# A change to a kernel

A Trainium2 kernel in Tile. Each change is traced through the code before it is run; then its result is given, and at the end why.

## The inputs

From the reference program:

~~~python
D_MODEL = 1024
BATCH = 1
SEQ = 1024
DEPTH = 1
CHUNK = 64
M_HEADS = 4
M_HEAD_DIM = D_MODEL // M_HEADS
M_WIDTH = M_HEADS * M_HEAD_DIM
CONV_K = 4
SGU_BLOCK = 128
SGU_GROUPS = 4
SGU_WIDTH = D_MODEL
SGU_GROUP_DIM = SGU_WIDTH // SGU_GROUPS
D_FF = 2816
PROJ_SIZES = (M_WIDTH, M_WIDTH, M_WIDTH, M_WIDTH, M_HEADS, M_HEADS, 2 * SGU_WIDTH, D_MODEL, D_MODEL)
N_PROJ = 4 * M_WIDTH + 2 * M_HEADS + 2 * SGU_WIDTH + 2 * D_MODEL
RMS_EPS = 1e-6
LN_EPS = 1e-5
kernel_name = "hybrid_mlstm_sgu_macaron_block"
_drawn_inputs = setup_inputs
def setup_inputs(seed: int = 0) -> dict:
    key = jax.random.key(seed)
    ks = jax.random.split(key, 20)
    L = DEPTH
    def nrm(k, shape, scale):
        return jax.random.normal(k, shape, jnp.float32) * scale
    return {
        'x': nrm(ks[0], (BATCH, SEQ, D_MODEL), 1.0),
        'ffn1_norm_g': 1.0 + nrm(ks[1], (L, D_MODEL), 0.05),
        'ffn1_w_in': nrm(ks[2], (L, D_MODEL, 2 * D_FF), D_MODEL ** -0.5),
        'ffn1_w_out': nrm(ks[3], (L, D_FF, D_MODEL), D_FF ** -0.5),
        'mix_norm_g': 1.0 + nrm(ks[4], (L, D_MODEL), 0.05),
        'w_mix_in': nrm(ks[5], (L, D_MODEL, N_PROJ), D_MODEL ** -0.5),
        'mlstm_conv_w': nrm(ks[6], (L, CONV_K, 2 * M_WIDTH), CONV_K ** -0.5),
        'mlstm_conv_b': nrm(ks[7], (L, 2 * M_WIDTH), 0.01),
        'mlstm_b_igate': nrm(ks[8], (L, M_HEADS), 0.1),
        'mlstm_b_fgate': jnp.linspace(3.0, 6.0, M_HEADS, dtype=jnp.float32) + nrm(ks[9], (L, M_HEADS), 0.1),
        'mlstm_head_norm_g': 1.0 + nrm(ks[10], (L, M_WIDTH), 0.05),
        'sgu_norm_g': 1.0 + nrm(ks[11], (L, SGU_WIDTH), 0.05),
        'sgu_norm_b': nrm(ks[12], (L, SGU_WIDTH), 0.01),
        'sgu_w_s': nrm(ks[13], (L, SGU_GROUPS, SGU_BLOCK, SGU_BLOCK), SGU_BLOCK ** -0.5),
        'sgu_b_s': 1.0 + nrm(ks[14], (L, SGU_GROUPS, SGU_BLOCK), 0.1),
        'w_mix_out': nrm(ks[15], (L, D_MODEL, D_MODEL), D_MODEL ** -0.5),
        'ffn2_norm_g': 1.0 + nrm(ks[16], (L, D_MODEL), 0.05),
        'ffn2_w_in': nrm(ks[17], (L, D_MODEL, 2 * D_FF), D_MODEL ** -0.5),
        'ffn2_w_out': nrm(ks[18], (L, D_FF, D_MODEL), D_FF ** -0.5),
        'final_norm_g': 1.0 + nrm(ks[19], (D_MODEL,), 0.05),
    }
def setup_inputs(seed=0):
    import zlib
    import numpy as np
    out = dict(_drawn_inputs(seed))
    spreads = {}
    factors = {'mlstm_conv_b': 8.0,
     'mlstm_b_igate': 64.0,
     'mlstm_head_norm_g': 4.565,
     'sgu_norm_g': 4.238,
     'sgu_norm_b': 31.478,
     'ffn2_norm_g': 3.236,
     'sgu_b_s': 2.774}
    for name, (base, spread) in spreads.items():
        noise = np.random.default_rng([zlib.crc32(name.encode()), seed]).standard_normal(out[name].shape)
        drawn = base * np.exp(spread * noise) if base else spread * noise
        out[name] = __import__('jax').numpy.asarray(drawn.astype(out[name].dtype))
    for name, factor in factors.items():
        out[name] = (out[name] * factor).astype(out[name].dtype)
    return out
~~~

## The kernel

This version passes the check below. Parts that the changes do not touch are left out, as marked.

~~~python
from contextlib import ExitStack
import concourse.bass as bass
import concourse.tile as tile
from concourse import mybir
from concourse.masks import make_identity
from concourse._compat import with_exitstack
F32 = mybir.dt.float32
F32R = mybir.dt.float32r
AF = mybir.ActivationFunctionType
ALU = mybir.AluOpType
P = 128
S = 1024
D = 1024
# ... lines 14 to 20 stand in the diff
NC = NH // CK
RMS_EPS = 1e-6
LN_EPS = 1e-5
@with_exitstack
def block_body(ctx, tc, x, ffn1_norm_g, ffn1_w_in, ffn1_w_out, mix_norm_g, w_mix_in, mlstm_conv_w,
               mlstm_conv_b, mlstm_b_igate, mlstm_b_fgate, mlstm_head_norm_g, sgu_norm_g, sgu_norm_b,
               sgu_w_s, sgu_b_s, w_mix_out, ffn2_norm_g, ffn2_w_in, ffn2_w_out, final_norm_g, out):
    nc = tc.nc
    V, A, PE, G = nc.vector, nc.scalar, nc.tensor, nc.gpsimd
    x = x[0]
# ... lines 31 to 39 stand in the diff
        for tag, b in bufs.items():
            psum[tag] = stack.enter_context(
                tc.tile_pool(name=f"{tag}{n}", bufs=b, space=bass.MemoryType.PSUM, reuse_waits="tile"))
# ... lines 43 to 58 stand in the diff
    warm = cst.tile([P, 1], F32, name="warm")
    G.memset(warm, 1.0)
    A.activation(out=warm, in_=warm, func=AF.Sqrt)
    ident = cst.tile([P, P], F32, name="ident")
    make_identity(nc, ident)
    ones = cst.tile([P, P], F32, name="ones")
    G.memset(ones, 1.0)
    rows = t512()[:, 0:P]
    at = 0
    col = {}
    for nm, src in (("g1", ffn1_norm_g), ("gm", mix_norm_g), ("g2", ffn2_norm_g), ("hg", mlstm_head_norm_g),
                    ("sg", sgu_norm_g), ("sb", sgu_norm_b), ("cb", mlstm_conv_b)):
        n = src.shape[-1] // P
        nc.sync.dma_start(out=rows[at:at + n, :], in_=src[0].rearrange("(a p) -> a p", p=P))
        col[nm] = at
        at += n
    for j in range(4):
        nc.sync.dma_start(out=rows[at:at + 16, :], in_=mlstm_conv_w[0, j].rearrange("(a p) -> a p", p=P))
        col["cw%d" % j] = at
        at += 16
    pt = psm()
    PE.transpose(out=pt[:, 0:P], in_=rows, identity=ident)
    par = cst.tile([P, P], F32, name="par")
# ... lines 82 to 88 stand in the diff
        raw = rawp.tile([P, n, nc_], F32, tag="raw", name="raw")
        rs = slice(ks[0] * P, (ks[0] + n) * P)
        nc.sync.dma_start(out=raw[:, 0:n, 0:2 * P],
                          in_=w_rows[rs, c0:c0 + 2 * P].rearrange("(k p) c -> p k c", p=P))
# ... lines 93 to 103 stand in the diff
        if todo:
            todo.pop(0)()
    def feature_pair(w_rows, c0, act, tag, kgroups=((0, 1, 2, 3), (4, 5, 6, 7)), ready=None, ts=slice(0, NH)):
        banks = [None, None]
        last = kgroups[-1][-1]
        first = kgroups[0][0]
        for ks in kgroups:
            w = ready.pop(0) if ready else load_unit(w_rows, ks, c0)
            for j in range(2):
                if banks[j] is None:
                    banks[j] = bank(tag)[:, ts]
                for i, k in enumerate(ks):
                    for pi, (a, b) in enumerate(PROD):
                        PE.matmul(out=banks[j], lhsT=w[:, a, i, j * P:(j + 1) * P], rhs=act[k][:, b, ts],
                                  start=(k == first and pi == 0), stop=(k == last and pi == 2))
        return banks
    def token_pair(w_rows, c0, act):
        banks = [None, None]
        for u, ks in enumerate(((0, 1, 2, 3), (4, 5, 6, 7))):
            w = load_unit(w_rows, ks, c0)
            for t in range(4):
                if banks[t // 2] is None:
                    banks[t // 2] = bank("mm")
                o = banks[t // 2][:, (t % 2) * 2 * P:(t % 2 + 1) * 2 * P]
                for i, k in enumerate(ks):
                    for pi, (a, b) in enumerate(PROD):
                        PE.matmul(out=o, lhsT=act[k][:, b, t * P:(t + 1) * P], rhs=w[:, a, i, :],
                                  start=(t % 2 == 0 and k == 0 and pi == 0),
                                  stop=(t % 2 == 1 and k == 7 and pi == 2), skip_group_check=True)
        return banks
    def token_pair_wide(w_rows, c0, extra, act):
        ws = [load_unit(w_rows, ks, c0, extra) for ks in ((0, 1, 2), (3, 4, 5), (6, 7))]
# ... lines 136 to 145 left out
    def split(src, dst):
        A.copy(out=dst[:, 0, :], in_=src)
        V.tensor_tensor(out=dst[:, 1, :], in0=src, in1=dst[:, 0, :].bitcast(F32), op=ALU.subtract)
    def newton(v, r, pool, n):
        t = pool.tile([P, n], F32, tag=f"nw{n}", name="nw")
        V.tensor_tensor(out=t, in0=r, in1=r, op=ALU.mult)
        V.tensor_tensor(out=t, in0=t, in1=v, op=ALU.mult)
        V.tensor_scalar(out=t, in0=t, scalar1=-0.5, scalar2=1.5, op0=ALU.mult, op1=ALU.add)
        V.tensor_tensor(out=r, in0=r, in1=t, op=ALU.mult)
    def split2(src, dst):
        A.copy(out=dst[:, 0], in_=src)
        V.tensor_tensor(out=dst[:, 1], in0=src, in1=dst[:, 0].bitcast(F32), op=ALU.subtract)
    class Stats:
        def __init__(self, n=4):
            self.acc, self.n = None, n
        def add(self, src):
            if self.acc is None:
                self.acc = sp.tile([P, NH], F32, tag="acc", name="acc", bufs=1)[:, 0:self.n * P]
                A.activation(out=self.acc, in_=src, func=AF.Square)
            else:
                sq = t512()[:, 0:self.n * P]
                A.activation(out=sq, in_=src, func=AF.Square)
                V.tensor_tensor(out=self.acc, in0=self.acc, in1=sq, op=ALU.add)
        def rstd(self):
            ps, n = psm(), self.n
            for t in range(n):
                PE.matmul(out=ps[:, t:t + 1], lhsT=self.acc[:, t * P:(t + 1) * P], rhs=ones[:, 0:1],
                          start=(t == 0), stop=(t == n - 1), skip_group_check=True)
            v = sp.tile([P, n], F32, tag=f"var{n}", name="var")
            V.tensor_scalar(out=v, in0=ps[:, 0:n], scalar1=1.0 / D, scalar2=RMS_EPS, op0=ALU.mult, op1=ALU.add)
            r = sp.tile([P, n], F32, tag=f"rstd{n}", name="rstd")
            A.activation(out=r, in_=v, func=AF.Sqrt)
            V.reciprocal(out=r, in_=r)
            newton(v, r, sp, n)
            return r
        def bcast(self):
            r = self.rstd()
            dg = t512()
            for t in range(4):
                V.tensor_scalar(out=dg[:, t * P:(t + 1) * P], in0=ident, scalar1=r[:, t:t + 1], scalar2=None,
# ... lines 186 to 192 stand in the diff
        res = [bigp.tile([P, 2, NH], F32R, tag="big", name="xn") for _ in range(KT)]
        def one(d):
            src = srcs[d]() if callable(srcs[d]) else srcs[d]
            t = t512()
            V.scalar_tensor_tensor(out=t, in0=src, scalar=pc(gname, d), in1=bc, op0=ALU.mult, op1=ALU.mult)
            split(t, res[d])
        for d in range(KT):
            if later:
                todo.append(lambda d=d: one(d))
# ... lines 202 to 272 stand in the diff
        Mp = pool("Mp", 8)
        qp = pool("qp", 1)
        xrp = pool("xrp", 2)
        prp = pool("prp", 2)
# ... lines 277 to 282 stand in the diff
        G.memset(v.bitcast(F32), 0.0)
        G.memset(v.bitcast(F32)[:, 0, :, HD:HD + 1], 1.0)
        halo = c1.tile([P, 16, 3], F32, name="halo")
        G.memset(halo, 0.0)
        Cst = [c1.tile([P, 2, HD + 2], F32, name=f"C{h}") for h in range(HEADS)]
        def gates(gT):
            f = gT[:, :, 4:8]
            sm = lambda n: ss.tile([P, NC, 4], F32, tag=n, name=n)
            u, z, z2, hh, mn = sm("u"), sm("z"), sm("z2"), sm("hh"), sm("mn")
            V.scalar_tensor_tensor(out=u, in0=f, scalar=-1.0, in1=f, op0=ALU.mult, op1=ALU.max)
            A.activation(out=u, in_=u, func=AF.Exp, scale=-1.0)
            V.tensor_scalar(out=z, in0=u, scalar1=2.0, scalar2=None, op0=ALU.add)
            V.reciprocal(out=z, in_=z)
            V.tensor_tensor(out=z, in0=z, in1=u, op=ALU.mult)
            V.tensor_tensor(out=z2, in0=z, in1=z, op=ALU.mult)
            V.tensor_scalar(out=hh, in0=z2, scalar1=1.0 / 13.0, scalar2=None, op0=ALU.mult)
            for n in (11.0, 9.0, 7.0, 5.0, 3.0):
                V.scalar_tensor_tensor(out=hh, in0=hh, scalar=1.0 / n, in1=z2, op0=ALU.add, op1=ALU.mult)
            V.scalar_tensor_tensor(out=hh, in0=hh, scalar=1.0, in1=z, op0=ALU.add, op1=ALU.mult)
            V.tensor_scalar(out=mn, in0=f, scalar1=0.0, scalar2=None, op0=ALU.min)
            V.scalar_tensor_tensor(out=mn, in0=hh, scalar=-2.0, in1=mn, op0=ALU.mult, op1=ALU.add)
            pl = psm()
            for c in range(NC):
                PE.transpose(out=pl[0:4, c * P:(c + 1) * P], in_=mn[:, c, :], identity=ident)
            lf = t512()
            A.copy(out=lf[0:4, :], in_=pl[0:4, :])
            pi_ = psm()
            for c in range(NC):
                PE.transpose(out=pi_[0:4, c * P:(c + 1) * P], in_=gT[:, c, 0:4], identity=ident)
            bl = t512()
# ... lines 313 to 350 left out
        def rsqrt(v, n, eps, scale=1.0):
            a = ss.tile([P, n], F32, tag=f"rs{n}", name="rs")
# ... lines 353 to 358 left out
        def sgu_v(xn):
            gz = [bigp.tile([P, D], F32, tag="big", name="gz") for _ in range(4)]
            stt = ss.tile([P, 4, 4, 6], F32, tag="stt", name="stt", bufs=1)
            gT = ss.tile([P, NC, 8], F32, tag="gT", name="gT")
            for c in range(4):
# ... lines 364 to 367 left out
                for t in range(4):
                    if c == 0:
                        V.tensor_tensor(out=gT[:, t, :], in0=b[t][:, 2 * P:2 * P + 8], in1=bif, op=ALU.add)
                        src = b[t][:, 0:2 * P]
                    else:
                        src = b[t // 2][:, (t % 2) * 2 * P:(t % 2 + 1) * 2 * P]
                    dst = gz[t][:, c * 2 * P:(c + 1) * 2 * P]
# ... lines 375 to 386 left out
        def sgu_mix(gz):
            Ms = []
            for ct in range(KT):
                ps = psm()
# ... lines 391 to 426 left out
        def mlstm(h, half, q, k, v, gt):
            rd, tk = gt
            bc = mbp.tile([P, 2, NH], F32, tag="mbc", name="mbc")
# ... lines 430 to 509 left out
            rs = rsqrt(vr, NC, LN_EPS)
# ... lines 511 to 515 left out
        def fillers(h, xn, Ms):
            Gt = []
            b = feature_pair(wmi, CO + h * HD, xn, "mm")
            for j in range(2):
                g = gp.tile([P, NH], F32, tag="G", name="G")
                A.activation(out=g, in_=b[j], func=AF.Sigmoid)
                Gt.append(g)
            for cb, fn in ((CGM, AF.Sigmoid), (CU, AF.Gelu), (CGS, AF.Sigmoid)):
                b = feature_pair(wmi, cb + h * HD, xn, "mm")
                for j in range(2):
                    t = t512()
                    A.activation(out=t, in_=b[j], func=fn)
                    dst = Gt[j] if cb == CGM else Ms[2 * h + j]
                    V.tensor_tensor(out=dst, in0=dst, in1=t, op=ALU.mult)
            return Gt
        def merge(h, num, Gt, Ms):
            for j in range(2):
                ph = psm()
                for c in range(NC):
                    PE.transpose(out=ph[:, c * P:(c + 1) * P], in_=num[:, c, j * P:(j + 1) * P], identity=ident)
                t = t512()
                V.scalar_tensor_tensor(out=t, in0=ph, scalar=pc("hg", 2 * h + j), in1=Gt[j], op0=ALU.mult, op1=ALU.mult)
                V.tensor_tensor(out=Ms[2 * h + j], in0=Ms[2 * h + j], in1=t, op=ALU.add)
        def mix_out(half, Ms):
            mh = []
            for ct in range(KT):
                mt = bigp.tile([P, 2, NH], F32R, tag="big", name="mh")
                split(Ms[ct], mt)
                mh.append(mt)
            st = Stats()
            for d in range(0, KT, 2):
# ... lines 547 to 572 stand in the diff
                num = mlstm(h, half, *cur, gt)
                Gt = fillers(h, xn, Ms)
                merge(h, num, Gt, Ms)
                if h + 1 < HEADS:
                    cur = qkv(h + 1, xn)
                if h == 0:
# ... lines 579 to 612 stand in the diff
                A.activation(out=r, in_=v, func=AF.Sqrt)
# ... lines 614 to 707 stand in the diff
_OUTS = [((1, 1024, 1024), 'float32')]
def kernel(**inputs):
    import numpy as _np
    import concourse.bacc as _bacc
    import concourse.tile as _tile
    from concourse import mybir as _mybir
    from concourse.bass_utils import run_bass_kernel_spmd as _run
    nc = _bacc.Bacc("TRN2", target_bir_lowering=False, num_devices=1)
    arrays, args = {}, []
    for name in _INS:
        a = _np.ascontiguousarray(inputs[name])
        arrays[f"in_{name}_dram"] = a
        args.append(nc.dram_tensor(f"in_{name}_dram", a.shape, _mybir.dt.from_np(a.dtype), kind="ExternalInput").ap())
    for i, (shape, dtype) in enumerate(_OUTS):
        args.append(nc.dram_tensor(f"out_{i}_dram", shape, _mybir.dt.from_np(_np.dtype(dtype)), kind="ExternalOutput").ap())
# ... lines 723 to 726 left out
~~~

## The check

Each version is built for the chip and then run in the instruction-level simulator with its race detector on. The run must end, and the outputs must be finite and agree with the reference within bounds. A version can fail by a data race, a semaphore race, a deadlock, NaN or inf, wrong values, a read of memory that it has not written, or a refusal by the build. The simulator fills memory that was never written with NaN and refuses most reads of bytes that still belong to an earlier tile. Tile gives a tile its slot at its first write; tiles of one tag take their slots in the order in which the code first writes them, while other ready work may be reordered; a deadlock over slots is found when the kernel is built.

## Change 1, to the kernel above

~~~diff
--- before.py
+++ after.py
@@ -14,7 +14,9 @@
 NH = 512
 KT = D // P
 DFF = 2816
-BLOCKS = [(0, 8), (8, 8), (16, 6)]
+NF = DFF // P
+BLOCKS = [(0, 3), (3, 3), (6, 3), (9, 3), (12, 3), (15, 3), (18, 2), (20, 2)]
+AHEAD = 5
 HEADS = 4
 HD = 256
 CK = 128
@@ -31,9 +33,8 @@
     out = out[0]
     cst = ctx.enter_context(tc.tile_pool(name="cst", bufs=1))
     rawp = ctx.enter_context(tc.tile_pool(name="rawp", bufs=3))
-    wp = ctx.enter_context(tc.tile_pool(name="wp", bufs=3))
     bigp = ctx.enter_context(tc.tile_pool(name="bigp", bufs=16))
-    tp = ctx.enter_context(tc.tile_pool(name="tp", bufs=5))
+    tps = []
     sp = ctx.enter_context(tc.tile_pool(name="sp", bufs=2))
     psum = {}
     def open_psum(stack, n, **bufs):
@@ -43,16 +44,21 @@
     def bank(tag):
         return psum[tag].tile([P, NH], F32, tag=tag, name=tag)
     f1 = ExitStack()
-    open_psum(f1, 1, mm=3, po=3, ml=2)
+    def open_temps(stack, n, bufs):
+        tps.append(stack.enter_context(tc.tile_pool(name=f"tp{n}", bufs=bufs, reuse_waits="tile")))
+    open_temps(f1, 1, 4)
+    open_psum(f1, 1, mm=6, ml=2)
     def t512():
-        return tp.tile([P, NH], F32, tag="t512", name="t512")
+        return tps[-1].tile([P, NH], F32, tag="t512", name="t512")
     def psm():
         return bank("ml")
     def load_tokens(h):
         ts = []
-        for t in range(4):
-            xt = bigp.tile([P, D], F32, tag="big", name="xtok")
-            nc.sync.dma_start(out=xt, in_=x[h * NH + t * P:h * NH + (t + 1) * P, :])
+        xv = x[h * NH:(h + 1) * NH, :].rearrange("(t p) d -> p t d", p=P)
+        for i in range(4):
+            xt = bigp.tile([P, 4, 2, P], F32, tag="big", name="xtok")
+            for j in range(2):
+                nc.sync.dma_start(out=xt[:, :, j, :], in_=xv[:, :, (4 * j + i) * P:(4 * j + i + 1) * P])
             ts.append(xt)
         return ts
     tok = [load_tokens(0), None]
@@ -82,7 +88,7 @@
     V.tensor_copy(out=par, in_=pt[:, 0:P])
     def pc(nm, i):
         return par[:, col[nm] + i:col[nm] + i + 1]
-    xd = [[tc.dram_tile([P, KT, NH], F32, name=f"xd{s}{h}") for h in range(2)] for s in range(2)]
+    xd = [[[tc.dram_tile([P, NH], F32, name=f"xd{s}{h}{d}") for d in range(KT)] for h in range(2)] for s in range(3)]
     def load_unit(w_rows, ks, c0, extra=None):
         n = len(ks)
         nc_ = 2 * P if extra is None else 2 * P + extra[1]
@@ -93,11 +99,12 @@
         if extra is not None:
             nc.sync.dma_start(out=raw[:, 0:n, 2 * P:nc_],
                               in_=w_rows[rs, extra[0]:extra[0] + extra[1]].rearrange("(k p) c -> p k c", p=P))
-        w = wp.tile([P, 2, n, nc_], F32R, tag="w", name="w")
+        w = wpool[0].tile([P, 2, n, nc_], F32R, tag="w", name="w")
         A.copy(out=w[:, 0, 0:n, :], in_=raw[:, 0:n, :])
         V.tensor_tensor(out=w[:, 1, 0:n, :], in0=raw[:, 0:n, :], in1=w[:, 0, 0:n, :].bitcast(F32),
                         op=ALU.subtract)
         return w
+    wpool = [None]
     PROD = ((0, 0), (0, 1), (1, 0))
     todo = []
     def spread():
@@ -186,7 +193,7 @@
                                 op0=ALU.mult)
             ps = psm()
             PE.matmul(out=ps, lhsT=ones, rhs=dg, start=True, stop=True)
-            bc = sp.tile([P, NH], F32, tag="bc", name="bc", bufs=1)
+            bc = sp.tile([P, NH], F32, tag="bc", name="bc", bufs=2)
             A.copy(out=bc, in_=ps)
             return bc
     def normed(srcs, gname, bc, later=False):
@@ -202,71 +209,191 @@
             else:
                 one(d)
         return res
-    def ffn_in(w_in, f0, xn, hp, ready=None):
-        gb = feature_pair(w_in, f0 * P, xn, "mm", ready=ready)
-        sg = []
-        for j in range(2):
-            t = t512()
-            A.activation(out=t, in_=gb[j], func=AF.Silu)
-            sg.append(t)
-        ub = feature_pair(w_in, DFF + f0 * P, xn, "mm")
-        hs = []
-        for j in range(2):
-            hf = t512()
-            V.tensor_tensor(out=hf, in0=sg[j], in1=ub[j], op=ALU.mult)
-            h = hp.tile([P, 2, NH], F32R, tag="h", name="h")
-            split(hf, h)
-            hs.append(h)
-        return hs
-    def ffn(w_in, w_out, xn, xs, hp, final, hooks={}, ready=None, parts=1):
-        for bi, (f0, n) in enumerate(BLOCKS):
-            hs = []
-            for f in range(f0, f0 + n, 2):
-                hs += ffn_in(w_in, f, xn, hp, ready if f == 0 else None)
+    def evens(src):
+        return src[:, :, 0, :], src[:, :, 1, :]
+    class Ffn:
+        def __init__(self, stack, n, w_in, w_out):
+            pool = lambda nm, b: stack.enter_context(tc.tile_pool(name=nm + n, bufs=b, reuse_waits="tile"))
+            self.tx, self.hp, self.wp, self.sp_ = pool("tx", 12), pool("hp", 8), pool("fw", 4), pool("fs", 3)
+            self.cp = pool("cp", 6)
+            self.w_in, self.w_out = w_in, w_out
+            self.B = {}
+            self.early = {}
+        def c512(self):
+            return self.cp.tile([P, NH], F32, tag="c", name="c")
+        def raw(self, f, d, both):
+            r = rawp.tile([P, 4, 2, P], F32, tag="raw", name="raw")
+            rs = slice(d * NH, (d + 1) * NH)
+            for j in range(2 if both else 1):
+                nc.sync.dma_start(out=r[:, :, j, :], in_=self.w_in[rs, j * DFF + f * P:j * DFF + (f + 1) * P]
+                                  .rearrange("(k p) c -> p k c", p=P))
+            return r
+        def unit(self, src, n=4):
+            w = self.wp.tile([P, 2, n, P], F32R, tag="fw", name="fw")
+            A.copy(out=w[:, 0], in_=src)
+            V.tensor_tensor(out=w[:, 1], in0=src, in1=w[:, 0].bitcast(F32), op=ALU.subtract)
+            return w
+        def prod(self, bank, w, b, start, stop):
+            for i in range(4):
+                for pi, (x, y) in enumerate(PROD):
+                    PE.matmul(out=bank, lhsT=w[:, x, i, :], rhs=self.B[b][i][:, y, :],
+                              start=(start and i == 0 and pi == 0), stop=(stop and i == 3 and pi == 2),
+                              skip_group_check=True)
+        def combine(self, a, b, op):
+            s = self.sp_.tile([P, 4, P], F32, tag="s", name="s")
+            V.tensor_tensor(out=s, in0=a, in1=b, op=op)
+            return s
+        def first_product(self, f):
+            e = self.hp.tile([P, 2, NH], F32, tag="h", name="early")
+            r1, r2 = self.raw(f, 0, False), self.raw(f, 1, False)
+            w1, w2 = self.unit(r1[:, :, 0, :]), self.unit(r2[:, :, 0, :])
+            a = bank("mm")
+            self.prod(a, w1, "11", True, False)
+            A.copy(out=e[:, 0, :], in_=a)
+            self.prod(a, w2, "21", False, True)
+            A.activation(out=e[:, 1, :], in_=a, func=AF.Silu)
+            self.early[f] = e
+        def group(self, f):
+            r1, r2 = self.raw(f, 0, True), self.raw(f, 1, True)
+            a11, a21 = evens(r1)
+            a12, a22 = evens(r2)
+            e = self.early.pop(f, None)
+            if e is None:
+                w = self.unit(a11)
+                a = bank("mm")
+                self.prod(a, w, "11", True, False)
+                p1 = self.c512()
+                A.copy(out=p1, in_=a)
+            else:
+                p1 = e[:, 0, :]
+            s1 = self.combine(a21, a22, ALU.add)
+            s2 = self.combine(s1, a11, ALU.subtract)
+            w = self.unit(s2)
+            b = bank("mm")
+            self.prod(b, w, "t2", True, True)
+            u2 = self.c512()
+            V.tensor_tensor(out=u2, in0=b, in1=p1, op=ALU.add)
+            if e is None:
+                w = self.unit(a12)
+                self.prod(a, w, "21", False, True)
+                sg1 = self.c512()
+                A.activation(out=sg1, in_=a, func=AF.Silu)
+            else:
+                sg1 = e[:, 1, :]
+            yield
+            s3 = self.combine(a11, a21, ALU.subtract)
+            w = self.unit(s3)
+            b = bank("mm")
+            self.prod(b, w, "t3", True, True)
+            u3 = self.c512()
+            V.tensor_tensor(out=u3, in0=b, in1=u2, op=ALU.add)
+            w = self.unit(s1)
+            d = bank("mm")
+            self.prod(d, w, "t1", True, False)
+            c22 = self.c512()
+            V.tensor_tensor(out=c22, in0=d, in1=u3, op=ALU.add)
+            w = self.unit(a22)
+            b = bank("mm")
+            self.prod(b, w, "t4", True, True)
+            V.tensor_tensor(out=u3, in0=b, in1=u3, op=ALU.add)
+            h1 = self.hp.tile([P, 2, NH], F32R, tag="h", name="h")
+            V.tensor_tensor(out=u3, in0=u3, in1=sg1, op=ALU.mult)
+            split(u3, h1)
+            s4 = self.combine(a12, s2, ALU.subtract)
+            w = self.unit(s4)
+            self.prod(d, w, "22", False, True)
+            V.tensor_tensor(out=u2, in0=d, in1=u2, op=ALU.add)
+            A.activation(out=u2, in_=u2, func=AF.Silu)
+            h2 = self.hp.tile([P, 2, NH], F32R, tag="h", name="h")
+            V.tensor_tensor(out=c22, in0=c22, in1=u2, op=ALU.mult)
+            split(c22, h2)
+            self.hs.append((h1, h2))
+            yield
+        def down(self, f0, n, hs, src, dst):
+            for d in range(0, KT, 2):
+                raw = rawp.tile([P, n, 2 * P], F32, tag="raw", name="raw")
+                nc.sync.dma_start(out=raw, in_=self.w_out[f0 * P:(f0 + n) * P, d * P:(d + 2) * P]
+                                  .rearrange("(k p) c -> p k c", p=P))
+                for j in range(2):
+                    w = self.unit(raw[:, :, j * P:(j + 1) * P], n)
+                    for t in range(2):
+                        xt = self.c512()
+                        G.dma_start(out=xt, in_=src[t][d + j])
+                        o = self.down_mm(w, n, [h[t] for h in hs], slice(0, NH))
+                        V.scalar_tensor_tensor(out=xt, in0=o, scalar=0.5, in1=xt, op0=ALU.mult, op1=ALU.add)
+                        G.dma_start(out=dst[t][d + j], in_=xt)
                 spread()
-                spread()
-            if bi in hooks:
-                hooks[bi]()
-            last = bi == len(BLOCKS) - 1
-            np_ = parts if last else 1
-            kg = tuple(tuple(range(a, min(a + 4, n))) for a in range(0, n, 4))
-            for part in range(np_):
-                ts = slice(part * NH // np_, (part + 1) * NH // np_)
-                for d in range(0, KT, 2):
-                    ob = feature_pair(w_out[f0 * P:(f0 + n) * P, :], d * P, hs, "po", kg, ts=ts)
+        def down_mm(self, w, n, hs, ts):
+            o = bank("mm")[:, ts]
+            for i in range(n):
+                for pi, (x, y) in enumerate(PROD):
+                    PE.matmul(out=o, lhsT=w[:, x, i, :], rhs=hs[i][:, y, ts], start=(i == 0 and pi == 0),
+                              stop=(i == n - 1 and pi == 2))
+            return o
+        def last(self, f0, n, hs, src, final, parts, hook):
+            ws = []
+            for d in range(0, KT, 2):
+                raw = rawp.tile([P, n, 2 * P], F32, tag="raw", name="raw")
+                nc.sync.dma_start(out=raw, in_=self.w_out[f0 * P:(f0 + n) * P, d * P:(d + 2) * P]
+                                  .rearrange("(k p) c -> p k c", p=P))
+                for j in range(2):
+                    w = self.tx.tile([P, 2, n, P], F32R, tag="tx", name="wl")
+                    A.copy(out=w[:, 0], in_=raw[:, :, j * P:(j + 1) * P])
+                    V.tensor_tensor(out=w[:, 1], in0=raw[:, :, j * P:(j + 1) * P], in1=w[:, 0].bitcast(F32),
+                                    op=ALU.subtract)
+                    ws.append(w)
+            for t in range(2):
+                xl = []
+                for part in range(parts[t]):
+                    ts = slice(part * NH // parts[t], (part + 1) * NH // parts[t])
+                    for d in range(KT):
+                        if part == 0:
+                            if d % 2 == 0:
+                                xl.append(self.tx.tile([P, 2, NH], F32, tag="tx", name="xl"))
+                            G.dma_start(out=xl[-1][:, d % 2, :], in_=src[t][d])
+                        o = self.down_mm(ws[d], n, [h[t] for h in hs], ts)
+                        xt = xl[d // 2][:, d % 2, ts]
+                        V.scalar_tensor_tensor(out=xt, in0=o, scalar=0.5, in1=xt, op0=ALU.mult, op1=ALU.add)
+                        final(t, d, part, xt)
+                        spread()
+                hook(t, [xl[d // 2][:, d % 2, :] for d in range(KT)])
+        def run(self, src, final, parts, hook):
+            self.hs = []
+            blocks = list(BLOCKS)
+            pend = None
+            for bi, (f0, n) in enumerate(blocks):
+                for f in range(f0, f0 + n):
+                    g = self.group(f)
+                    next(g)
+                    if pend is not None:
+                        self.down(*pend)
+                        pend = None
+                    next(g)
                     spread()
-                    for j in range(2):
-                        xt = xs[d + j][:, ts]
-                        V.scalar_tensor_tensor(out=xt, in0=ob[j], scalar=0.5, in1=xt, op0=ALU.mult, op1=ALU.add)
-                        if last:
-                            final(d + j, part, xt)
+                hs, self.hs = self.hs, []
+                if bi < len(blocks) - 1:
+                    pend = (f0, n, hs, src if bi == 0 else xd[2], xd[2])
+                else:
+                    self.last(f0, n, hs, xd[2], final, parts, hook)
+        def operands(self, i, get):
+            b12, b22, b11, b21 = get(0, i, 1), get(1, i, 1), get(0, i, 0), get(1, i, 0)
+            def put(key, src):
+                pool, tag = (self.tx, "tx") if key in ("t1", "t2", "t3") else (bigp, "big")
+                t = pool.tile([P, 2, NH], F32R, tag=tag, name="b")
+                split(src, t)
+                self.B.setdefault(key, []).append(t)
+            t3 = self.c512()
+            V.tensor_tensor(out=t3, in0=b22, in1=b12, op=ALU.subtract)
+            put("t3", t3)
+            V.tensor_tensor(out=b12, in0=b12, in1=b11, op=ALU.subtract)
+            put("t1", b12)
+            V.tensor_tensor(out=t3, in0=b22, in1=b12, op=ALU.subtract)
+            put("t2", t3)
+            V.tensor_tensor(out=b21, in0=b21, in1=t3, op=ALU.subtract)
+            put("22", b22)
+            put("t4", b21)
     wmi = w_mix_in[0]
     CQ, CK_, CV, CO, CI, CU, CZV, CGM, CGS = 0, 1024, 2048, 3072, 4096, 4104, 5128, 6152, 7176
-    wsT = cst.tile([P, 4, P], F32, name="wsT")
-    t1 = cst.tile([P, KT, P], F32, name="t1")
-    future = cst.tile([P, P], F32, name="future")
-    bif = cst.tile([P, 8], F32, name="bif")
-    nc.sync.dma_start(out=bif[:, 0:4], in_=mlstm_b_igate[0].partition_broadcast(P))
-    nc.sync.dma_start(out=bif[:, 4:8], in_=mlstm_b_fgate[0].partition_broadcast(P))
-    def setup():
-        wraw = t512()
-        nc.sync.dma_start(out=wraw.rearrange("p (g s) -> p g s", g=4), in_=sgu_w_s[0].rearrange("g t s -> t g s"))
-        ps = psm()
-        for g in range(4):
-            PE.transpose(out=ps[:, g * P:(g + 1) * P], in_=wraw[:, g * P:(g + 1) * P], identity=ident)
-        V.tensor_copy(out=wsT.rearrange("p g t -> p (g t)"), in_=ps)
-        G.memset(wsT[64:P, :, 0:64], 0.0)
-        bsb = t512()
-        nc.sync.dma_start(out=bsb, in_=sgu_b_s[0].rearrange("g t -> (g t)").partition_broadcast(P))
-        ps = psm()
-        PE.matmul(out=ps, lhsT=ones, rhs=wsT.rearrange("p g t -> p (g t)"), start=True, stop=True)
-        for ct in range(KT):
-            g = ct // 2
-            V.scalar_tensor_tensor(out=t1[:, ct, :], in0=ps[:, g * P:(g + 1) * P], scalar=pc("sb", ct),
-                                   in1=bsb[:, g * P:(g + 1) * P], op0=ALU.mult, op1=ALU.add)
-        G.memset(future, 0.0)
-        G.affine_select(out=future, in_=future, compare_op=ALU.is_ge, fill=1e30, base=0, pattern=[[1, P]],
-                        channel_multiplier=-1)
     def mix(mx, xnm):
         pool = lambda n, b: mx.enter_context(tc.tile_pool(name=n, bufs=b, reuse_waits="tile"))
         c1 = pool("mc", 1)
@@ -277,6 +404,32 @@
         mbp = pool("mbp", 1)
         gp = pool("gp", 2)
         ss = pool("ss", 1)
+        wpool[0] = pool("wp", 3)
+        wsT = c1.tile([P, 4, P], F32, name="wsT")
+        t1 = c1.tile([P, KT, P], F32, name="t1")
+        future = c1.tile([P, P], F32, name="future")
+        bif = c1.tile([P, 8], F32, name="bif")
+        nc.sync.dma_start(out=bif[:, 0:4], in_=mlstm_b_igate[0].partition_broadcast(P))
+        nc.sync.dma_start(out=bif[:, 4:8], in_=mlstm_b_fgate[0].partition_broadcast(P))
+        def setup():
+            wraw = t512()
+            nc.sync.dma_start(out=wraw.rearrange("p (g s) -> p g s", g=4), in_=sgu_w_s[0].rearrange("g t s -> t g s"))
+            ps = psm()
+            for g in range(4):
+                PE.transpose(out=ps[:, g * P:(g + 1) * P], in_=wraw[:, g * P:(g + 1) * P], identity=ident)
+            V.tensor_copy(out=wsT.rearrange("p g t -> p (g t)"), in_=ps)
+            G.memset(wsT[64:P, :, 0:64], 0.0)
+            bsb = t512()
+            nc.sync.dma_start(out=bsb, in_=sgu_b_s[0].rearrange("g t -> (g t)").partition_broadcast(P))
+            ps = psm()
+            PE.matmul(out=ps, lhsT=ones, rhs=wsT.rearrange("p g t -> p (g t)"), start=True, stop=True)
+            for ct in range(KT):
+                g = ct // 2
+                V.scalar_tensor_tensor(out=t1[:, ct, :], in0=ps[:, g * P:(g + 1) * P], scalar=pc("sb", ct),
+                                       in1=bsb[:, g * P:(g + 1) * P], op0=ALU.mult, op1=ALU.add)
+            G.memset(future, 0.0)
+            G.affine_select(out=future, in_=future, compare_op=ALU.is_ge, fill=1e30, base=0, pattern=[[1, P]],
+                            channel_multiplier=-1)
         mcar = c1.tile([4, 1], F32, name="mcar")
         G.memset(mcar, 0.0)
         v = c1.tile([P, 2, NC, HD + 2], F32R, name="v")
@@ -547,26 +700,28 @@
                 b = feature_pair(w_mix_out[0], d * P, mh, "po")
                 for j in range(2):
                     xr = xrp.tile([P, NH], F32, tag="xr", name="xr")
-                    nc.sync.dma_start(out=xr, in_=xd[0][half][:, d + j, :])
+                    nc.sync.dma_start(out=xr, in_=xd[0][half][d + j])
                     V.tensor_tensor(out=xr, in0=b[j], in1=xr, op=ALU.add)
-                    nc.sync.dma_start(out=xd[1][half][:, d + j, :], in_=xr)
+                    nc.sync.dma_start(out=xd[1][half][d + j], in_=xr)
                     st.add(xr)
             return st.bcast()
         def reload(dram):
             def ld(d):
                 t = xrp.tile([P, NH], F32, tag="xr", name="xr")
-                nc.sync.dma_start(out=t, in_=dram[:, d, :])
+                nc.sync.dma_start(out=t, in_=dram[d])
                 return t
             return [lambda d=d: ld(d) for d in range(KT)]
         xn2 = [None, None]
+        bcs = []
         prev = None
         for half in range(2):
             xn = xnm[half]
             if half == 0:
+                setup()
                 gz, gt = sgu_v(xn)
             cur = qkv(0, xn)
             if half == 1:
-                bc2 = mix_out(0, prev)
+                bcs.append(mix_out(0, prev))
                 gz, gt = sgu_v(xn)
             Ms = sgu_mix(gz)
             for h in range(HEADS):
@@ -579,34 +734,26 @@
                     if half == 0:
                         xnm[1] = normed(reload(xd[0][1]), "gm", xnm[1])
                     else:
-                        xn2[0] = normed(reload(xd[1][0]), "g2", bc2)
+                        xn2[0] = normed(reload(xd[1][0]), "g2", bcs[0])
             prev = Ms
-        xn2[1] = mix_out(1, prev)
-        return xn2
+        bcs.append(mix_out(1, prev))
+        return xn2[0], bcs
     with f1:
-        xp = f1.enter_context(tc.tile_pool(name="x1p", bufs=16, reuse_waits="tile"))
-        hp = f1.enter_context(tc.tile_pool(name="h1p", bufs=9, reuse_waits="tile"))
-        xs = [[], []]
-        xns = [[], []]
+        ffn1 = Ffn(f1, "1", ffn1_w_in[0], ffn1_w_out[0])
         st2 = [Stats(), Stats()]
-        def transposed(h, d):
-            ps = psm()
+        dgs = []
+        xns = []
+        xnm = [None, None]
+        def scales(h):
+            dg = sp.tile([P, NH], F32, tag="bc", name="dg", bufs=2)
             for t in range(4):
-                PE.transpose(out=ps[:, t * P:(t + 1) * P], in_=tok[h][t][:, d * P:(d + 1) * P], identity=ident)
-            xt = xp.tile([P, NH], F32, tag="x", name="x")
-            V.tensor_copy(out=xt, in_=ps)
-            xs[h].append(xt)
-            return xt
-        def first():
-            dg = sp.tile([P, NH], F32, tag="bc", name="dg", bufs=1)
-            ready = []
-            for t in range(4):
-                ssq = sp.tile([P, 2], F32, tag="ssq", name="ssq", bufs=4)
-                for i in range(2):
+                ssq = sp.tile([P, 4], F32, tag="ssq", name="ssq", bufs=4)
+                for i in range(4):
                     junk = t512()
-                    A.activation(out=junk, in_=tok[0][t][:, i * NH:(i + 1) * NH], func=AF.Square,
+                    A.activation(out=junk[:, 0:2 * P], in_=tok[h][i][:, t], func=AF.Square,
                                  accum_out=ssq[:, i:i + 1])
                 v = sp.tile([P, 1], F32, tag="v1", name="v1", bufs=4)
+                V.tensor_tensor(out=ssq[:, 0:2], in0=ssq[:, 0:2], in1=ssq[:, 2:4], op=ALU.add)
                 V.tensor_tensor(out=v, in0=ssq[:, 0:1], in1=ssq[:, 1:2], op=ALU.add)
                 V.tensor_scalar(out=v, in0=v, scalar1=1.0 / D, scalar2=RMS_EPS, op0=ALU.mult, op1=ALU.add)
                 r = sp.tile([P, 1], F32, tag="r1", name="r1", bufs=4)
@@ -614,94 +761,103 @@
                 V.reciprocal(out=r, in_=r)
                 newton(v, r, sp, 1)
                 V.tensor_scalar(out=dg[:, t * P:(t + 1) * P], in0=ident, scalar1=r, scalar2=None, op0=ALU.mult)
-            for d in range(KT):
-                ps = bank("po" if d % 2 else "ml")
-                for t in range(4):
-                    PE.matmul(out=ps[:, t * P:(t + 1) * P], lhsT=tok[0][t][:, d * P:(d + 1) * P],
-                              rhs=dg[:, t * P:(t + 1) * P], start=(t == 0), stop=(t == 3), skip_group_check=True)
-                xt = bigp.tile([P, 2, NH], F32R, tag="big", name="xn")
-                A.activation(out=xt[:, 0, :], in_=ps, func=AF.Copy, scale=pc("g1", d))
-                V.scalar_tensor_tensor(out=xt[:, 1, :], in0=ps, scalar=pc("g1", d), in1=xt[:, 0, :].bitcast(F32),
-                                       op0=ALU.mult, op1=ALU.subtract)
-                xns[0].append(xt)
-                if d in (0, 4):
-                    ready.append(load_unit(ffn1_w_in[0], range(d, d + 4), 0))
-            for d in range(KT):
-                todo.append(lambda d=d: transposed(0, d))
-            return ready
-        def second():
-            st = Stats()
-            tok[1] = load_tokens(1)
-            def step(d):
-                st.add(transposed(1, d))
-            for d in range(KT):
-                todo.append(lambda d=d: step(d))
-            todo.append(lambda: xns[1].extend(normed(xs[1], "g1", st.bcast(), True)))
-        def fin1(h):
-            def f(d, part, xt):
-                st2[h].add(xt)
-                nc.sync.dma_start(out=xd[0][h][:, d, :], in_=xt)
-            return f
-        xnm = [None, None]
-        bcs = [None, None]
-        def third():
-            setup()
-            xnm[0] = normed(xs[0], "gm", bcs[0], True)
-        ready = first()
-        ffn(ffn1_w_in[0], ffn1_w_out[0], xns[0], xs[0], hp, fin1(0), {0: second}, ready)
-        bcs[0] = st2[0].bcast()
-        ffn(ffn1_w_in[0], ffn1_w_out[0], xns[1], xs[1], hp, fin1(1), {0: third})
-        xnm[1] = st2[1].bcast()
+            dgs.append(dg)
+        def scaled(h, d):
+            ps = psm()
+            for t in range(4):
+                PE.matmul(out=ps[:, t * P:(t + 1) * P], lhsT=tok[h][d % 4][:, t, d // 4, :],
+                          rhs=dgs[h][:, t * P:(t + 1) * P], start=(t == 0), stop=(t == 3), skip_group_check=True)
+            return ps
+        def residual(h, d):
+            ps = psm()
+            for t in range(4):
+                PE.transpose(out=ps[:, t * P:(t + 1) * P], in_=tok[h][d % 4][:, t, d // 4, :], identity=ident)
+            xt = t512()
+            V.tensor_copy(out=xt, in_=ps)
+            G.dma_start(out=xd[1][h][d], in_=xt)
+        def get(j, i, t):
+            b = ffn1.c512()
+            A.activation(out=b, in_=scaled(t, 4 * j + i), func=AF.Copy, scale=pc("g1", 4 * j + i))
+            return b
+        scales(0)
+        for d in range(KT):
+            ps = scaled(0, d)
+            xt = bigp.tile([P, 2, NH], F32R, tag="big", name="xn")
+            A.activation(out=xt[:, 0, :], in_=ps, func=AF.Copy, scale=pc("g1", d))
+            V.scalar_tensor_tensor(out=xt[:, 1, :], in0=ps, scalar=pc("g1", d), in1=xt[:, 0, :].bitcast(F32),
+                                   op0=ALU.mult, op1=ALU.subtract)
+            xns.append(xt)
+        ffn1.B["11"], ffn1.B["21"] = xns[:4], xns[4:]
+        tok[1] = load_tokens(1)
+        ffn1.first_product(0)
+        scales(1)
+        for i in range(4):
+            ffn1.first_product(i + 1)
+            for d in (i, i + 4):
+                residual(0, d)
+                residual(1, d)
+            ffn1.operands(i, get)
+        def fin1(t, d, part, xt):
+            st2[t].add(xt)
+            G.dma_start(out=xd[0][t][d], in_=xt)
+        def hook1(t, xs):
+            if t == 0:
+                xnm[0] = normed(xs, "gm", st2[0].bcast(), True)
+            else:
+                while todo:
+                    spread()
+                xnm[1] = st2[1].bcast()
+        ffn1.run(xd[1], fin1, (1, 1), hook1)
     with ExitStack() as mx:
         open_psum(mx, 2, mm=3, po=2, ml=3)
-        xn2 = mix(mx, xnm)
+        open_temps(mx, 2, 5)
+        xn2, bcs = mix(mx, xnm)
     with ExitStack() as f2:
-        open_psum(f2, 3, mm=3, po=3, ml=2)
-        xp = f2.enter_context(tc.tile_pool(name="x2p", bufs=16, reuse_waits="tile"))
-        hp = f2.enter_context(tc.tile_pool(name="h2p", bufs=9, reuse_waits="tile"))
-        xs = [[], []]
-        for h in range(2):
-            for d in range(KT):
-                xt = xp.tile([P, NH], F32, tag="x", name="x")
-                nc.sync.dma_start(out=xt, in_=xd[1][h][:, d, :])
-                xs[h].append(xt)
-        def fourth():
-            xn2[1] = normed(xs[1], "g2", xn2[1], True)
-        fg = []
-        def fifth():
-            fg.append(bigp.tile([P, D], F32, tag="big", name="fg"))
-            nc.sync.dma_start(out=fg[0], in_=final_norm_g.partition_broadcast(P))
-        def fin2(h, parts):
-            n = 4 // parts
-            sts = [Stats(n) for _ in range(parts)]
-            ys = []
-            def f(d, part, xt):
-                sts[part].add(xt)
-                ps = psm()
+        open_psum(f2, 3, mm=6, ml=2)
+        open_temps(f2, 3, 4)
+        ffn2 = Ffn(f2, "2", ffn2_w_in[0], ffn2_w_out[0])
+        ffn2.B["11"], ffn2.B["21"] = xn2[:4], xn2[4:]
+        def get2(j, i, t):
+            b = ffn2.c512()
+            d = 4 * j + i
+            G.dma_start(out=b, in_=xd[1][t][d])
+            V.scalar_tensor_tensor(out=b, in0=b, scalar=pc("g2", d), in1=bcs[t], op0=ALU.mult, op1=ALU.mult)
+            return b
+        ffn2.first_product(0)
+        for i in range(4):
+            ffn2.first_product(i + 1)
+            ffn2.operands(i, get2)
+        PARTS = (1, 2)
+        sts = [[Stats(4 // p) for _ in range(p)] for p in PARTS]
+        fg = bigp.tile([P, D], F32, tag="big", name="fg")
+        nc.sync.dma_start(out=fg, in_=final_norm_g.partition_broadcast(P))
+        ys = []
+        def fin2(h, d, part, xt):
+            n = 4 // PARTS[h]
+            sts[h][part].add(xt)
+            ps = psm()
+            for t in range(n):
+                PE.transpose(out=ps[:, t * P:(t + 1) * P], in_=xt[:, t * P:(t + 1) * P], identity=ident)
+            if d % 2 == 0:
+                ys.append(bigp.tile([P, n, 2 * P], F32, tag="big", name="y"))
+            V.tensor_tensor(out=ys[-1][:, :, (d % 2) * P:(d % 2 + 1) * P],
+                            in0=ps[:, 0:n * P].rearrange("p (t c) -> p t c", c=P),
+                            in1=fg[:, None, d * P:(d + 1) * P].to_broadcast([P, n, P]), op=ALU.mult)
+            if d < KT - 1:
+                return
+            r = sts[h][part].rstd()
+            t0 = h * NH + part * n * P
+            ov = out[t0:t0 + n * P, :].rearrange("(t p) c -> p t c", p=P)
+            for i in range(4):
+                y = ys.pop(0)
                 for t in range(n):
-                    PE.transpose(out=ps[:, t * P:(t + 1) * P], in_=xt[:, t * P:(t + 1) * P], identity=ident)
-                if d % 2 == 0:
-                    ys.append(bigp.tile([P, n, 2 * P], F32, tag="big", name="y"))
-                V.tensor_tensor(out=ys[-1][:, :, (d % 2) * P:(d % 2 + 1) * P],
-                                in0=ps[:, 0:n * P].rearrange("p (t c) -> p t c", c=P),
-                                in1=fg[0][:, None, d * P:(d + 1) * P].to_broadcast([P, n, P]), op=ALU.mult)
-                if d < KT - 1:
-                    return
-                r = sts[part].rstd()
-                t0 = h * NH + part * n * P
-                ov = out[t0:t0 + n * P, :].rearrange("(t p) c -> p t c", p=P)
-                for i in range(4):
-                    y = ys.pop(0)
-                    for t in range(n):
-                        if t == n - 1:
-                            A.activation(out=y[:, t, :], in_=y[:, t, :], func=AF.Copy, scale=r[:, t:t + 1])
-                        else:
-                            V.tensor_scalar(out=y[:, t, :], in0=y[:, t, :], scalar1=r[:, t:t + 1], scalar2=None,
-                                            op0=ALU.mult)
-                    nc.sync.dma_start(out=ov[:, :, i * 2 * P:(i + 1) * 2 * P], in_=y)
-            return f
-        ffn(ffn2_w_in[0], ffn2_w_out[0], xn2[0], xs[0], hp, fin2(0, 1), {0: fourth, 2: fifth})
-        ffn(ffn2_w_in[0], ffn2_w_out[0], xn2[1], xs[1], hp, fin2(1, 2), parts=2)
+                    if t == n - 1:
+                        A.activation(out=y[:, t, :], in_=y[:, t, :], func=AF.Copy, scale=r[:, t:t + 1])
+                    else:
+                        V.tensor_scalar(out=y[:, t, :], in0=y[:, t, :], scalar1=r[:, t:t + 1], scalar2=None,
+                                        op0=ALU.mult)
+                nc.sync.dma_start(out=ov[:, :, i * 2 * P:(i + 1) * 2 * P], in_=y)
+        ffn2.run(xd[1], fin2, PARTS, lambda t, xs: None)
 _INS = ['x', 'ffn1_norm_g', 'ffn1_w_in', 'ffn1_w_out', 'mix_norm_g', 'w_mix_in', 'mlstm_conv_w', 'mlstm_conv_b',
         'mlstm_b_igate', 'mlstm_b_fgate', 'mlstm_head_norm_g', 'sgu_norm_g', 'sgu_norm_b', 'sgu_w_s', 'sgu_b_s',
         'w_mix_out', 'ffn2_norm_g', 'ffn2_w_in', 'ffn2_w_out', 'final_norm_g']
~~~

### Trace

1. Diff, hunk by hunk. `BLOCKS` becomes eight blocks that cover f 0..21. Pool `wp` moves into `mix`, and `tp` becomes staged pools of 4, 5 and 4 slots. PSUM in both FFN stages becomes mm=6, ml=2. Token tiles become `[P,4,2,P]`. `xd` becomes 3x2x8 DRAM tiles. `bc` gets 2 slots. `ffn` becomes class `Ffn` with pools tx 12, hp 8, fw 4, fs 3, cp 6. `setup` moves into `mix`. `bcs` is returned. Both FFN drivers are rewritten, with `residual`, `operands`, `last` and hooks.

2. Algebra. The a's are weight quadrants: a11 gate/low rows, a12 gate/high rows, a21 up/low, a22 up/high. B quadrants are feature half by token half. The code forms T1=B12-B11, T2=B22-T1, T3=B22-B12, and `b21 - t3` = -T4. Weights: s1=a21+a22, s2=s1-a11, s3=a11-a21, s4=a12-s2. Then u2=M1+S2T2 and u3=u2+S3T3. c22=u3+S1T1 is up for tokens 1. u3+A22(-T4) is up for tokens 0. d gains S4B22, and d+u2 is gate for tokens 1. a=A11B11+A12B21 is gate for tokens 0. h1 and h2 pair matching halves. The seven products give the right four quadrants.

3. Is `t3` reused safely? `put("t3", t3)` reads it before the T2 write, and b12 is overwritten only after T3 used it. Tile tracks these WAR pairs.

4. Token indices. Tile i, slot j holds columns (4j+i)*P, and reads use `tok[h][d % 4][:, t, d // 4, :]`. For d=5: i=1, j=1, column block 5. It matches. `ssq` has four columns per t, i=0..3, summed in two steps, so all 1024 features count.

5. Shape in `scales`: out is `junk[:, 0:2 * P]` [P,256], while in is `tok[h][i][:, t]` [P,2,128]. Element counts are equal and both are contiguous. Whether the builder demands equal dims is not shown; the Trainium skill does not say. The hardware pattern itself is legal. This stays as a risk.

6. Slots of `big` in stage 1 (16). tok[0] 4 + xns 8 + tok[1] 4 = 16. `operands(i)` writes "22" and "t4", two more. Its four `get` calls are the last readers of tok[0][i] and tok[1][i], because `residual` for d=i,i+4 precedes and `scales(1)` came earlier. Two slots are freed per trip and two taken, for i=0, 1 and 3 alike.

7. Slots of `h` (8). Five early tiles. Groups 0 and 1 add 4 while early 0 and 1 leave: 3+4=7. Group 2: h1 makes 8; early 2 is last read by `in1=sg1` before h1's split, so h2 finds a slot. Group 3 writes no h in its first half; `self.down(*pend)` then retires six. Middle blocks: 6 live at most before the down. The last pair of blocks has 2 groups each, 4 h tiles.

8. `raw` (3): r1, r2 live across the yield, and `down` cycles through the third. `fs` (3): s1,s2,s3; s1 and s3 are finished before s4. `cp` (6): at most u2, sg1, u3, c22 plus p1; across `down`, u2 and sg1 leave four for xt. In `operands`: four gets plus t3 = 5. No cycle.

9. `tx` (12): t1,t2,t3 by 4 = 12. `last` writes 8 wl after the last group has read those, then 4 xl for t=0, so 12. `hook1` at t=0 defers reads of these xl into `todo`. At t=1, d=0, a new xl is first written by DMA. Could this lock? `one(1)` is queued behind d=1's `sq = t512()` in tag order, and that sq needs the new xl; waiting for the old xl tile would therefore be a cycle. But ws[0] has its last reader at t=1, d=0: `down_mm(ws[d], ...)` does not read xl and needs only a mm bank. These matmuls are ready work, and they retire ws[0], whose slot serves the new xl. At d=2 ws[1] has retired, at d=4 more, at d=6 more. Tile takes slots from a free pool, so no wait remains unmet. In stage 2 with parts (1,2), old xl have no deferred readers.

10. `while todo: spread()` drains before f1 closes, so no xl is read after its pool closes.

11. `bc` (2): dg0, dg1, then the two broadcasts, after `get` finished. bcs[0] comes in half 1 after the gm broadcasts were read; bcs[1] at the end. Both live in `get2`: two slots. `acc` (1): st2[0].acc is consumed by rstd before st2[1] begins. In stage 2 part 0 reaches rstd at d=7 before part 1.

12. Stage 2 `big`: xn2[0] 8 + "22","t4" 8 = 16, then fg is a seventeenth. Its DMA waits until some operand retires. Nothing in the groups reads fg, so they proceed; the y tiles follow fg in order. No cycle.

13. DRAM. xd[1] is written by `residual` for both halves and all d before `run`. Block 0 reads xd[1] and writes xd[2]; later blocks read and write xd[2]; `last` reads it. Each is a Tile DRAM tile, so completion waits are generated even between GpSimd DMAs, which the Trainium skill's DMA page says no queue orders. xd[0] is written by fin1 and xd[1] again by mix_out before `get2` and stage 2.

14. PSUM. Six mm plus two ml makes eight banks. Bank a is read mid-group by `A.copy`, then continued with start=False; the PSUM page of the Trainium skill allows a synchronised mid-group read, and reads leave the bits alone. Each bank holds one group at a time. "po" is used only inside mix, which opens po=2.

15. Space in stage 1, in bytes: ident, ones, par 1536; raw 12288; big 65536; acc+bc 6144; tp 8192; tx 49152; hp 32768; fw 16384; fs 6144; cp 12288. Sum 210432. Small sp tags at 32 bytes each: ssq, v1, r1 4 slots each (384), nw1, nw4, var4, rstd4 (256), n=2 kinds (192), warm 32, together 864. Total 211296 against about 212,800. It fits by about 1.5 KiB. Stage 2 is the same. Mix grows by 2048 for bc; its total cannot be formed, as pool lines are left out.

16. Operands: GpSimd touches only SBUF and DRAM. VectorE reads at most one PSUM input in each new op. fp32 DMAs do not cast. `setup` runs before `sgu_v` and `sgu_mix`, so wsT and t1 are written before use.

17. Weighing: no certain fault was met. The riskiest new access is the xl write at t=1, closed by `self.down_mm(ws[d], n, ...)` retiring ws[0]. Remaining risks are the tight space (H), the activation shape (H) and slot deadlock (D). The forecast is a pass.

Verdict before the run: it passes the check (chance of passing: 77 in 100).

### Result

The version passed the check. It also gave the right result on a Trainium2 chip.

## Why change 1 passed

A near version deadlocked:

~~~text
DeadlockException: Deadlock detected!
Tile b_535 (needed by I-536, InstTensorCopy from kernel.py::152) is waiting for a slot of tag 'big' of pool 'bigp' (bufs=16); all of that tag's slots are held by xn_249, xn_257, xn_265, xn_273, xn_281, xn_289, xn_297, xn_305, xtok_308, xtok_310, xtok_312, xtok_314, xtok_76, xtok_78, xtok_80, xtok_82.
Tile c_743 (needed by I-744, InstTensorTensor from kernel.py::384) is waiting for a slot of tag 'c' (without tag= or offset=, a tile's tag is its name) of pool 'cp1' (bufs=6); all of that tag's slots are held by c_500, c_527, c_618, c_645, c_729, c_736.
[cut]
~~~

From that version to this one (the hunks that bear on the fault; 3 others are left out):

~~~diff
--- before.py
+++ after.py
@@ -55,7 +55,9 @@
     def load_tokens(h):
         ts = []
-        for t in range(4):
-            xt = bigp.tile([P, D], F32, tag="big", name="xtok")
-            nc.sync.dma_start(out=xt, in_=x[h * NH + t * P:h * NH + (t + 1) * P, :])
+        xv = x[h * NH:(h + 1) * NH, :].rearrange("(t p) d -> p t d", p=P)
+        for i in range(4):
+            xt = bigp.tile([P, 4, 2, P], F32, tag="big", name="xtok")
+            for j in range(2):
+                nc.sync.dma_start(out=xt[:, :, j, :], in_=xv[:, :, (4 * j + i) * P:(4 * j + i + 1) * P])
             ts.append(xt)
         return ts
@@ -765,5 +766,5 @@
             ps = psm()
             for t in range(4):
-                PE.matmul(out=ps[:, t * P:(t + 1) * P], lhsT=tok[h][t][:, d * P:(d + 1) * P],
+                PE.matmul(out=ps[:, t * P:(t + 1) * P], lhsT=tok[h][d % 4][:, t, d // 4, :],
                           rhs=dgs[h][:, t * P:(t + 1) * P], start=(t == 0), stop=(t == 3), skip_group_check=True)
             return ps
@@ -771,5 +772,5 @@
             ps = psm()
             for t in range(4):
-                PE.transpose(out=ps[:, t * P:(t + 1) * P], in_=tok[h][t][:, d * P:(d + 1) * P], identity=ident)
+                PE.transpose(out=ps[:, t * P:(t + 1) * P], in_=tok[h][d % 4][:, t, d // 4, :], identity=ident)
             xt = t512()
             V.tensor_copy(out=xt, in_=ps)
@@ -793,5 +794,5 @@
         for i in range(4):
             ffn1.first_product(i + 1)
-            for d in (2 * i, 2 * i + 1):
+            for d in (i, i + 4):
                 residual(0, d)
                 residual(1, d)
~~~

The tightest new place is tag `big`, with 16 slots. When `ffn1.operands(0, get)` begins, four tiles of `tok[0]`, eight `xns` and four of `tok[1]` hold all of them, and the products still need `xns`. `put("22", b22)` and `put("t4", b21)` each need a slot.

`xt = bigp.tile([P, 4, 2, P], F32, tag="big", name="xtok")` keeps it right. Tile i holds column blocks i and i+4 of all four token groups, so `for d in (i, i + 4)` and the four `get` calls are its last readers. Two token tiles retire and two operands arrive on every trip.

The near version's tile held one token group with all columns. `lhsT=tok[h][t][:, d * P:(d + 1) * P]` reads all four tiles of a half for every d, so none could retire before the last trip. Its message names exactly this set for `b_535`: eight `xn` and eight `xtok`. That its copy is the first `put("22", ...)` is likely. The wait of `c_743` on `cp1` is likely a knock-on.

The rule, that a tile needs a free slot at its first write, comes from the message. Whether regrouping the `residual` calls to `(i, i + 4)` was needed by itself is not run.

The trace in hindsight. Step 6 decided it: 4 + 8 + 4 = 16, then two out and two in per trip, which is the place where the near version locked. Step 17 names the `xl` write of step 9 as the riskiest instead; that reasoning holds, but no printed run shows it failing.

The pass settles the activation shape of step 5 and the space of step 15: 210432 + 864 = 211296 of about 212,800 bytes, about 1,500 left. It also settles that `fg` as a seventeenth tile in step 12 does not lock, and that mix fits, which step 15 could not total because pool lines are left out.

To carry over. When a full tag must take new tiles inside a loop, list each holder's last reader per trip: a tile cut along an axis that every trip reads stays held to the last trip, while one cut along the loop's own axis retires in its trip.
